# A change to a kernel

A Trainium2 kernel in Tile. Each change is traced through the code before it is run; then its result is given, and at the end why.

## The inputs

From the reference program:

~~~python
D_MODEL = 1024
BATCH = 1
SEQ = 1024
DEPTH = 1
RET_HEADS = 4
RET_DK = 256
RET_DV = 512
RET_CHUNK = 128
RET_QK_W = RET_HEADS * RET_DK
RET_V_W = RET_HEADS * RET_DV
ATT_GROUPS = ((128, 1), (512, 4), (2048, 16))
N_ATT_GROUPS = len(ATT_GROUPS)
ATT_HEADS_PER_GROUP = 4
ATT_HEAD_DIM = 128
ATT_GROUP_W = ATT_HEADS_PER_GROUP * ATT_HEAD_DIM
N_ATT_HEADS = N_ATT_GROUPS * ATT_HEADS_PER_GROUP
REL_BUCKETS = 32
REL_MAX_DIST = 2048
D_FF = 4 * D_MODEL
N_BRANCHES = 2
RMS_EPS = 1e-6
GN_EPS = 1e-5
ROPE_BASE = 10000.0
IN_SIZES = ([RET_QK_W, RET_QK_W, RET_V_W, RET_V_W]
            + [ATT_GROUP_W] * (3 * N_ATT_GROUPS)
            + [D_MODEL] * N_BRANCHES)
IN_COLS = sum(IN_SIZES)
IN_OFFSETS = [sum(IN_SIZES[:i + 1]) for i in range(len(IN_SIZES) - 1)]
kernel_name = "hybrid_retention_dilated_attn_block"
_drawn_inputs = setup_inputs
def setup_inputs(seed: int = 0) -> dict:
    key = jax.random.key(seed)
    ks = jax.random.split(key, 18)
    nrm = jax.random.normal
    f32 = jnp.float32
    return {
        "x": nrm(ks[0], (BATCH, SEQ, D_MODEL), f32),
        "c": nrm(ks[1], (BATCH, D_MODEL), f32),
        "w_ada": nrm(ks[2], (DEPTH, D_MODEL, 6 * D_MODEL), f32) * D_MODEL ** -0.5,
        "b_ada": nrm(ks[3], (DEPTH, 6 * D_MODEL), f32) * 0.02,
        "norm1_g": 1.0 + 0.02 * nrm(ks[4], (DEPTH, D_MODEL), f32),
        "w_in": nrm(ks[5], (DEPTH, D_MODEL, IN_COLS), f32) * D_MODEL ** -0.5,
        "rel_bias": nrm(ks[6], (REL_BUCKETS, N_ATT_HEADS), f32) * 0.5,
        "ret_gn_g": 1.0 + 0.02 * nrm(ks[7], (DEPTH, RET_V_W), f32),
        "ret_gn_b": 0.02 * nrm(ks[8], (DEPTH, RET_V_W), f32),
        "w_ret_out": nrm(ks[9], (DEPTH, RET_V_W, D_MODEL), f32) * RET_V_W ** -0.5,
        "w_att_out": nrm(ks[10], (DEPTH, ATT_GROUP_W, D_MODEL), f32) * ATT_GROUP_W ** -0.5,
        "w_o": nrm(ks[11], (DEPTH, D_MODEL, D_MODEL), f32) * D_MODEL ** -0.5,
        "norm2_g": 1.0 + 0.02 * nrm(ks[12], (DEPTH, D_MODEL), f32),
        "w_ff1": nrm(ks[13], (DEPTH, D_MODEL, D_FF), f32) * D_MODEL ** -0.5,
        "w_ff2": nrm(ks[14], (DEPTH, D_FF, D_MODEL), f32) * D_FF ** -0.5,
        "norm_f_g": 1.0 + 0.02 * nrm(ks[15], (D_MODEL,), f32),
    }
def setup_inputs(seed=0):
    import zlib
    import numpy as np
    out = dict(_drawn_inputs(seed))
    spreads = {}
    factors = {'norm1_g': 5.291,
     'ret_gn_g': 21.418,
     'ret_gn_b': 21.525,
     'norm2_g': 13.749,
     'norm_f_g': 21.063,
     'rel_bias': 14.762}
    for name, (base, spread) in spreads.items():
        noise = np.random.default_rng([zlib.crc32(name.encode()), seed]).standard_normal(out[name].shape)
        drawn = base * np.exp(spread * noise) if base else spread * noise
        out[name] = __import__('jax').numpy.asarray(drawn.astype(out[name].dtype))
    for name, factor in factors.items():
        out[name] = (out[name] * factor).astype(out[name].dtype)
    return out
~~~

## The kernel

This version passes the check below. Parts that the changes do not touch are left out, as marked.

~~~python
import itertools
import math
from contextlib import ExitStack
import numpy as np
import concourse.bass as bass
import concourse.tile as tile
from concourse import mybir
from concourse._compat import with_exitstack
F32 = mybir.dt.float32
F32R = mybir.dt.float32r
AF = mybir.ActivationFunctionType
ALU = mybir.AluOpType
AX = mybir.AxisListType
P = 128
D = 1024
S = 1024
NK = D // P
H = 4
C = 128
NC = S // C
DV = 512
# ... lines 22 to 61 left out
                raw = self.pool.tile([P, 1024], F32, tag="raw", name=f"raw{i}")
# ... lines 63 to 106 left out
def block_kernel(ctx, tc, io, stop=None, dbg=None):
# ... lines 108 to 111 left out
    dram = ctx.enter_context(tc.tile_pool(name="dram", bufs=1, space=bass.MemoryType.DRAM))
    cst = ctx.enter_context(tc.tile_pool(name="cst", bufs=1))
    wraw = ctx.enter_context(tc.tile_pool(name="wraw", bufs=3))
# ... lines 115 to 164 left out
    class Blocks:
# ... lines 166 to 225 left out
        def run(self, items, sums, before=lambda q, n: None, after=lambda q, n: None, ahead=()):
            items_ahead = lambda i: i + 1 < len(items) and items[i + 1][1] in ahead
            for i, (q, n) in enumerate(items):
                before(q, n)
                self.mm(q, n)
                if n in ahead:
# ... lines 232 to 236 left out
                if n not in ahead:
# ... lines 238 to 249 left out
    decay = right0.tile([P, H * C], F32, name="decay")
# ... lines 251 to 321 left out
        for g in range(3):
            bias_rows(g)
        rs = rstd_of(ss1, "n1", xpool)
        mod1(0)
        nc.vector.tensor_scalar_add(bs1, vec[:, VC_BADA + SC1:VC_BADA + SC1 + NK], 1.0)
        h1_mods(0)
        first["rb"] = [rstd_bcast(rs, 4 * j, 4, f"n1{j}") for j in range(2)]
        prepare(1)
        for j in range(2):
            h1_scale(0, j)
        mod1(1, (SC1,))
        h1_low(0)
        first["lows"].pop(0)()
        mod1(1, (SH1,))
    def bias_rows(g):
        ps = ps_s(f"pb{g}")[:12, :384]
        nc.tensor.matmul(ps, rel[:33], bias_cut(onehot, g)[:33], start=True, stop=True)
        r = bias_cut(rows, g)[:12]
        nc.scalar.copy(r, ps)
    def bias_out(g):
        for a in range(4):
            src = brow_d[g][4 * g + a:4 * g + a + 1]
            nc.sync.dma_start(bias_d[g][a], src.to_broadcast([P, 384]))
    def mod1(k, parts=(SC1, SH1)):
        for i in parts:
            i += k
            t = early[i]
            nc.vector.scalar_tensor_tensor(t, t, 1.0, cb, op0=ALU.mult, op1=ALU.mult, accum_out=mods[:, i:i + 1])
    def mod_prep(i):
        def prep(raw):
            nc.vector.scalar_tensor_tensor(raw, raw, 1.0, cb, op0=ALU.mult, op1=ALU.mult,
                                           accum_out=mods[:, i:i + 1])
            nc.vector.tensor_add(mods[:, i:i + 1], mods[:, i:i + 1], vec[:, VC_BADA + i:VC_BADA + i + 1])
        return prep
    def mod_load(i):
        return io["w_ada"][i], mod_prep(i)
    def h1_mods(k):
        sh = mods[:, SH1 + k:SH1 + k + 1]
        nc.vector.tensor_add(sh, sh, vec[:, VC_BADA + SH1 + k:VC_BADA + SH1 + k + 1])
        nc.vector.scalar_tensor_tensor(a1[:, k:k + 1], mods[:, SC1 + k:SC1 + k + 1], bs1[:, k:k + 1],
                                       vec[:, VC_N1 + k:VC_N1 + k + 1], op0=ALU.add, op1=ALU.mult)
    def h1_scale(k, j=None):
        ts = slice(0, S) if j is None else slice(512 * j, 512 * j + 512)
        t = xt[k][:, ts]
        nc.vector.scalar_tensor_tensor(t, t, a1[:, k:k + 1], rb1 if j is None else first["rb"][j],
                                       op0=ALU.mult, op1=ALU.mult)
        nc.scalar.activation(hh[k][:, ts], t, AF.Identity, bias=mods[:, SH1 + k:SH1 + k + 1])
    def h1_low(k):
        nc.vector.scalar_tensor_tensor(hl[k], xt[k], mods[:, SH1 + k:SH1 + k + 1], fv(hh[k]),
                                       op0=ALU.add, op1=ALU.subtract)
    def proj_mm(ps, w, ks=range(NK)):
        outs = ps if isinstance(ps, list) else [ps[:, 0, :], ps[:, 1, :]]
        for k in ks:
            mm3(outs, wk(w, k), hx[k], k == 0, k == NK - 1)
    def proj_gen(ps, w):
        for k in range(NK):
            proj_mm(ps, w, [k])
            yield
    def at(gen, n, call):
        for i, _ in enumerate(gen):
            if i == n:
                call()
            yield
    def drain(gen):
        for _ in gen:
            pass
    def weave(main, n, fill, m, lag=0, rest=True):
        done = 0
        for i, _ in enumerate(main):
            while i >= lag and done * (n - lag) < (i + 1 - lag) * m:
                next(fill, None)
                done += 1
        if rest:
            drain(fill)
    ret_ctx = ExitStack()
    R = {}
    def open_ret():
        x_ctx.close()
        R["p"] = ret_ctx.enter_context(tc.tile_pool(name="ret", bufs=1, reuse_waits="tile"))
        R["state"] = R["p"].tile([P, 2, DV], F32, name="state")
# ... lines 402 to 408 stand in the diff
    WN = ("11", "12", "22", "s1", "s2", "s3", "s4")
    wv_d = {n: [dram.tile([P, 1024], F32, name=f"wrv{n}{j}") for j in range(4)] for n in WN}
    ws_d = {n: [dram.tile([P, 1024], F32, name=f"wro{n}{j}") for j in range(4)] for n in WN}
    WB = {"s1": 2, "s3": 2, "11": 0, "12": 1, "22": 3}
    copies = [(d, src, n, j) for d, src in ((wv_d, "w_rv"), (ws_d, "w_ret_out"))
              for ns in (("s1", "s3"), ("11",), ("12",), ("22",)) for j in range(4) for n in ns]
    def copy_block():
        if copies:
            d, src, n, j = copies.pop(0)
            nc.sync.dma_start(d[n][j], io[src][WB[n], j])
            if n == "s3":
                quarter_sums(d, io[src], j)
    def quarter_sums(d, src, j):
        s1, s2, s3, s4 = (d[f"s{i}"][j] for i in (1, 2, 3, 4))
        def add(out, x):
            nc.gpsimd.dma_start(out, x, accum_op=ALU.add, max_dma_last_dim=8192)
        add(s1, src[3, j])
        add(s3, src[0, j])
        nc.gpsimd.dma_start(s2, s1)
        add(s2, src[0, j])
        nc.gpsimd.dma_start(s4, s2)
        add(s4, src[1, j])
    def dma_sum(out, x, y):
        flat = lambda t: t.rearrange("p a b -> p (a b)").rearrange("p (a b) -> p a b", b=2048)
        nc.gpsimd.dma_start(flat(out), flat(x))
        nc.gpsimd.dma_start(flat(out), flat(y), accum_op=ALU.add, max_dma_last_dim=8192)
    def gn_signs():
        for i, v in enumerate((VC_GNG, VC_GNB)):
            nc.vector.tensor_copy(gnv[i][:, :16], vec[:, v:v + 16])
            nc.vector.tensor_scalar_mul(gnv[i][:, 16:], vec[:, v:v + 16], -1.0)
    def result_sums():
        b11, b12, b21, b22 = (y_d[:, i] for i in range(4))
        dma_sum(yt_d["t1"], b11, b12)
        dma_sum(yt_d["t3"], b12, b22)
        dma_sum(yt_d["t2"], yt_d["t1"], b22)
        dma_sum(yt_d["t4"], yt_d["t2"], b21)
    hd = {}
    NG = H * NC
    qk_d = [dram.tile([P, 4, S], F32, name=f"qkd{h}") for h in range(H)]
    v_d = [dram.tile([P, NC, 2, DV], F32, name=f"vd{h}") for h in range(H)]
    def fetch(i):
        h, c = divmod(i, NC)
        if i > 1:
            hd["qk", i] = R["p"].tile([P, 4, C], F32, tag="qk", bufs=4, name=f"qk{h}{c}")
        elif i == 0:
            t = whl.tile([P, 1024], F32, tag="wl", name="qk01").rearrange("p (a b c) -> p a b c", a=2, b=4)
            for j in range(2):
                hd["qk", j] = t[:, j]
                nc.sync.dma_start(t[:, j], qk_d[0][:, :, j * C:(j + 1) * C])
        if i > 1:
            nc.sync.dma_start(hd["qk", i], qk_d[h][:, :, c * C:(c + 1) * C])
        if i > 0:
            v = R["p"].tile([P, 2, DV], F32R, tag="V", bufs=4, name=f"v{h}{c}")
        else:
            v = whl.tile([P, 1024], F32R, tag="wh", name="v00").rearrange("p (a b) -> p a b", a=2)
        hd["v", i] = v
        nc.sync.dma_start(fv(v), v_d[h][:, c])
    def flat(ps):
        return ps.rearrange("p a b -> p (a b)")
# ... lines 468 to 474 stand in the diff
        nc.scalar.copy(t[:, 0], src)
        nc.gpsimd.tensor_sub(t[:, 1], src, fv(t[:, 0]))
        hd["j", i] = t
    def s_kt(i):
        p = R["p"]
        g = i
        h, c = divmod(g, NC)
        t = hd["j", g]
        ps = ps_s(f"sT{h}{c}")
        for i in range(2):
            nc.tensor.matmul(ps[:, :2 * C], t[:, 0, 2 + i, :], t[:, :, i, :], start=i == 0, stop=False,
                             skip_group_check=True)
            nc.tensor.matmul(ps[:, :C], t[:, 1, 2 + i, :], t[:, 0, i, :], start=False, stop=i == 1,
                             skip_group_check=True)
        pk = ps_s(f"kT{h}{c}", (P, 2, P)) if c < NC - 1 else None
        if pk is not None:
            for i in range(2):
                nc.tensor.transpose(pk[:, i, :], hd["qk", g][:, 2 + i], ident)
        sm = p.tile([P, C], F32, tag="sm", bufs=1, name=f"sm{h}{c}")
        smh = p.tile([P, C], F32R, tag="smh", bufs=2, name=f"smh{h}{c}")
        sml = p.tile([P, C], F32R, tag="sml", bufs=2, name=f"sml{h}{c}")
        nc.scalar.copy(sm, ps[:, :C])
        nc.vector.tensor_add(sm, sm, ps[:, C:2 * C])
        nc.vector.tensor_mul(sm, sm, decay[:, h * C:(h + 1) * C])
        nc.scalar.copy(smh, sm)
        nc.vector.tensor_sub(sml, sm, fv(smh))
        hd["s", g] = (smh, sml)
        if pk is not None:
            kd = ct[:, CS_KDEC + h:CS_KDEC + h + 1]
            kh = p.tile([P, 2, P], F32R, tag="kh", bufs=1, name=f"kh{h}{c}")
            kl = p.tile([P, 2, P], F32R, tag="kl", bufs=1, name=f"kl{h}{c}")
            nc.scalar.mul(kh, pk, kd)
            nc.vector.scalar_tensor_tensor(flat(kl), flat(pk), kd, fv(flat(kh)), op0=ALU.mult, op1=ALU.subtract)
            hd["k", g] = (kh, kl)
    def on_T(h, c):
        po = ps_s(f"oT{h}{c}", (P, 4, P))
        on = hd["o", h, c]
        if c == 0:
            hd["on", h] = [etile(f"on{h}{e}") for e in range(4)]
        for e in range(4):
            nc.tensor.transpose(po[:, e, :], on[:, e * P:(e + 1) * P], ident)
        for e in range(4):
            nc.scalar.copy(hd["on", h][e][:, c * C:(c + 1) * C], po[:, e, :])
    def u_final(h, es=range(4)):
        for e in es:
            i = h * 4 + e
            t = hd["on", h][e]
            for hf in range(2):
                neg = 16 if hf == i % 2 else 0
                b = t[:, 512 * hf:512 * hf + 512]
                nc.scalar.activation(b, b, AF.Identity, scale=gnv[0][:, neg + i:neg + i + 1],
                                     bias=gnv[1][:, neg + i:neg + i + 1])
            nc.vector.tensor_mul(t, t, hd["srg", h, e])
            nc.sync.dma_start(y_d[:, 2 * (i % 2):2 * (i % 2) + 2, i // 2], t.rearrange("p (t x) -> p t x", t=2))
    def normed(g):
        h, c = divmod(g, NC)
        po, ba, gr = hd["o", h, c]
        nb = R["p"].tile([P, 1], F32, tag="nb", bufs=2, name=f"nb{h}{c}")
        nc.vector.scalar_tensor_tensor(nb, ba[:, 0:1], -1.0, gr, op0=ALU.mult, op1=ALU.mult)
        on = R["p"].tile([P, DV], F32, tag="on", bufs=2, name=f"onm{h}{c}")
        nc.scalar.activation(on, po, AF.Identity, scale=gr, bias=nb)
        hd["o", h, c] = on
    def chunk(h, c, ahead, w=None):
        p = R["p"]
        g = NC * h + c
        if g + 3 < NG:
            fetch(g + 3)
# ... lines 542 to 551 stand in the diff
        st, sh, sl = R["state"], R["sh"], R["sl"]
        if c < NC - 1:
            kh, kl = hd["k", g]
            kv = ps_mm(f"kv{h}{c}")
# ... lines 556 to 562 stand in the diff
            nc.vector.tensor_copy(flat(st), flat(kv))
# ... lines 564 to 574 stand in the diff
            for i in range(2):
                mm3([po], (t[:, 0, i, :], t[:, 1, i, :]), [(sh[:, i, :], sl[:, i, :])], i == 0, False)
        mm3([po], hd["s", g], [(vh, vl)], c == 0, True)
# ... lines 578 to 587 stand in the diff
        nc.vector.bn_stats(bn, po)
        nc.vector.bn_aggr(ba, bn)
        nc.vector.tensor_add(gr, ba[:, 1:2], ct[:, CS_EPS + h:CS_EPS + h + 1])
        nc.gpsimd.tensor_tensor(gr, gr, mhalf[:, 0:1], op=ALU.pow)
        hd["o", h, c] = po, ba, gr
        if c % 4 == 3:
            hd["srg", h, c // 4] = etile(f"srg{h}{c // 4}")
            nc.scalar.activation(hd["srg", h, c // 4], flat(hd["rgp"]), AF.Silu)
        if h > 0 and 1 < c < 6:
            u_final(h - 1, (c - 2,))
    def wsplit(ap):
        return ap, split_w
    va_d = [dram.tile([S, 512], F32, name=f"vad{g}") for g in range(3)]
    aq_d = {(p, g, a): dram.tile([P, S], F32, name=f"aqd{p}{g}{a}") for p in range(2) for g in range(3) for a in range(2)}
    h12_d = [dram.tile([P, 2, 512], F32, name=f"h12d{m}") for m in range(4)]
    av = {}
    def av_k(g, k, w):
        ws = slice((k % 2) * 512, (k % 2) * 512 + 512)
        if k == 0:
            av[g] = [ps_s(f"av{g}{c}") for c in range(NC)]
        if g == 0:
            parts = ((hh, 0), (hl, 0), (hh, 1)) if k == 0 else ((hh, 1), (hh, 0), (hl, 0))
            groups = (parts[:1], parts[1:2], parts[2:]) if k == 0 else (parts[:2], parts[2:])
        else:
            parts = ((hh, 1), (hh, 0), (hl, 0))
            groups = (parts,)
        for group in groups:
            for c in range(NC):
                for x, j in group:
                    nc.tensor.matmul(av[g][c], x[k][:, c * C:(c + 1) * C], w[j][:, ws], start=k == 0 and (x, j) == parts[0],
                                     stop=k == NK - 1 and (x, j) == parts[2], skip_group_check=True)
        for c in range(NC) if k == NK - 1 else ():
            if c % 2 == 0:
                t = x4(f"avo{g}{c}")
            o = t[:, DV * (c % 2):DV * (c % 2) + DV]
            nc.scalar.copy(o, av[g][c])
            nc.sync.dma_start(va_d[g][c * C:(c + 1) * C], o)
    def split_first(raw):
        hi = whl.tile([P, 1024], F32R, tag="wh", name=raw.name + "h")
        lo = whl.tile([P, 1024], F32R, tag="wl", name=raw.name + "l")
        nc.scalar.copy(hi, raw)
        first["lows"].append(lambda: nc.vector.tensor_sub(lo, raw, fv(hi)))
        return hi, lo
    split_first.weight = True
    def av_first(kk):
        def body(ahead, w):
            for k in (2 * kk, 2 * kk + 1):
                if k == 0:
                    for j, rb in enumerate(first["rb"]):
                        nc.scalar.copy(rb1[:, 512 * j:512 * j + 512], rb)
                if k % 2 == 0:
                    ahead(1)
                if k + 1 < NK:
                    h1_mods(k + 1)
                    h1_scale(k + 1)
                    if first["lows"]:
                        first["lows"].pop(0)()
                        h1_low(k + 1)
                        if k + 2 < NK:
                            mod1(k + 2)
                    elif k + 2 < NK:
                        mod1(k + 2, (SC1,))
                        h1_low(k + 1)
                        mod1(k + 2, (SH1,))
                    else:
                        h1_low(k + 1)
                if k in (6, 7):
                    avb_split(k - 6)
                av_k(0, k, w)
                if k == 3:
                    first["release"]()
                if k == 4:
                    for g in range(3):
                        nc.sync.dma_start(brow_d[g], bias_cut(rows, g)[:12])
                    avb_load(0)
                    avb_load(1)
                    for j in range(2):
                        avb_fetch(4, j)
                if k == 5:
                    for j in range(2):
                        avb_sum(j, "s1")
                    avb_load(2)
                    avb_load(3)
                if k == NK - 1:
                    for m in range(4):
                        nc.sync.dma_start(h12_d[m][:, 0], fv(hh[2 * m][:, 512:]))
                        nc.sync.dma_start(h12_d[m][:, 1], fv(hl[2 * m][:, 512:]))
                    sh = mods[:, SH1:SH1 + NK].rearrange("p (m j) -> p m j", j=2)
                    nc.vector.tensor_sub(dsh1, sh[:, :, 0], sh[:, :, 1])
        return body
    XA = {}
    for m in range(4):
        XA["11", m] = hh[2 * m][:, :512], hl[2 * m][:, :512]
# ... lines 681 to 735 left out
        raw = AB["w", i, j] = cs[:, j] if n == "s3" else x4(f"abr{n}{j}")
# ... lines 737 to 742 left out
        if j is not None and ABSEQ[m] in ("s1", "s2", "s4"):
# ... lines 744 to 747 left out
        nc.scalar.activation(hi, raw, AF.Copy, scale=sign)
# ... lines 749 to 753 left out
        if j is not None and ABSEQ[m] in ("s1", "s2"):
# ... lines 755 to 771 left out
    def avb_post(i, p):
# ... lines 773 to 793 left out
        nc.sync.dma_start(va_d[int(blk[0])][c * C:(c + 1) * C], r1 if n == "s4" else r2)
    def av_blocks(ahead):
# ... lines 796 to 836 left out
            r = wraw.tile([P, 1024], F32, tag="raw", name=f"wa{q}{part}")
        nc.sync.dma_start(r, src[2 * i + part - 1])
        BA.raw[q, part] = r
# ... lines 840 to 847 left out
    def a_out(q, n, x, y=None):
# ... lines 849 to 866 left out
        if n in ("12", "21"):
            if pair[0] == "g":
                dst = gate_d[GATES[2 * pair[1] + i]]
            elif pair[0] == "s":
                dst = srg_d[pair[1]][i]
# ... lines 872 to 889 left out
    srg_d = [[dram.tile([P, S], F32, name=f"srgd{h}{i}") for i in range(2)] for h in range(H)]
    gate_d = [dram.tile([P, S], F32, name=f"gated{i}") for i in range(16)]
    BA = Blocks("qa", XA, ["x"] * 4 + ["wh", "wl"] * 3, lambda kind: True, a_place, a_two, a_temps, a_out)
    def queries_keys(ahead):
# ... lines 894 to 923 left out
        values(ahead)
# ... lines 925 to 973 left out
            t = wraw.tile([P, 2, DV], F32R, tag="raw", name=f"vo{i}{p}")
# ... lines 975 to 991 left out
    def values(ahead):
# ... lines 993 to 995 left out
        for i, (hp, n) in enumerate(VSEQ):
# ... lines 997 to 1000 left out
            for p in range(4):
# ... lines 1002 to 1017 left out
                if i == last - 1 and p in (1, 2):
                    jit_qk(p - 1)
                if i == last - 1 and p == 3:
                    ahead(2)
# ... lines 1022 to 1036 left out
    for h in range(H):
        for c in range(NC):
            steps.add((lambda h, c: lambda ahead, *w: chunk(h, c, ahead, *w))(h, c),
# ... lines 1040 to 1259 left out
        pl = p.tile([P, 512], F32R, tag="ptl", bufs=3, name=f"ptl{pair}{g}{a}{bank[0]}")
        nc.scalar.copy(ph[:, :n], pt[:, :n])
        nc.vector.tensor_sub(pl[:, :n], pt[:, :n], fv(ph[:, :n]))
        return ph, pl
    def pv_mm(g, a, bank, pt, acc, seen):
        ph, pl = pt
        runs = []
        for i, (q, half, k) in enumerate(bank):
            if runs and runs[-1][2] == k and q == runs[-1][1] + runs[-1][3] and q % 4 != 0:
                runs[-1][3] += 1
            else:
                runs.append([i, q, k, 1])
        for i, q, k, n in runs:
            cs = slice(i * 128, (i + n) * 128)
            bk = q // 4
            o = acc[:, bk, (q % 4) * 128:(q % 4 + n) * 128]
            v = (vblk(g, k, a, 0), vblk(g, k, a, 1))
            first = bk not in seen
            seen.add(bk)
            nc.tensor.matmul(o, v[1], ph[:, cs], start=first, stop=False, skip_group_check=True)
            nc.tensor.matmul(o, v[0], pl[:, cs], start=False, stop=False, skip_group_check=True)
            nc.tensor.matmul(o, v[0], ph[:, cs], start=False, stop=True, skip_group_check=True)
    def pv_end(pair, g, a, acc):
        f = flat(acc)
        sumt = A["P", 0, a][:, :1024]
        if g == 0:
            nc.scalar.copy(sumt, f)
        else:
            r = 4 * g
            sv = sumt.rearrange("p (i r) -> p r i", r=r)
            nc.vector.tensor_add(sv, f.rearrange("p (r i) -> p r i", r=r), sv)
        if g == 2:
            h = 2 * pair + a
            ah = A["r1"].tile([P, S], F32R, tag="att", bufs=8, name=f"ah{h}")
            al = A["r1"].tile([P, S], F32R, tag="att", bufs=8, name=f"al{h}")
            nc.scalar.copy(ah, sumt)
            nc.vector.tensor_sub(al, sumt, fv(ah))
            A["att", h] = (ah, al)
    def pv(pair, *groups):
        items = [(g, a, bank) for g in groups for a in range(2) for bank in PT[g]]
        accs = {}
        queue = []
        def mm(g, a, bank, pt):
            if (g, a) not in accs:
                accs[g, a] = (ps_mm(f"pv{pair}{g}{a}"), set())
            pv_mm(g, a, bank, pt, *accs[g, a])
            if bank is PT[g][-1]:
                pv_end(pair, g, a, accs[g, a][0])
                return True
            return False
        for item in items:
            if item[2] is PT[item[0]][0]:
                del A["scaled", item[0], item[1]]
            queue.append((*item, pv_tr(pair, *item)))
            yield item is items[2]
            if len(queue) == 3:
                yield mm(*queue.pop(0))
        for item in queue:
            yield mm(*item)
    def weave_pv(main, n, pair, *groups):
        parts, waits = sum(4 * len(PT[g]) for g in groups), 2 * len(groups) + 1
        heavy = max(1.0, (parts - waits) / max(1, n - waits))
        total = parts + waits * (heavy - 1)
        done = share = 0
        for wait in pv(pair, *groups):
            share += heavy if wait else 1
            while done * total < share * n:
                next(main, None)
                done += 1
        drain(main)
    combos = [(g, a) for g in (1, 2, 0) for a in range(2)]
    def att_step(pair, i):
        g, a = combos[i]
        def body(*args):
            ps = ps_mm(f"ak{pair}{i}")
            gen = proj_gen(ps, args[-1])
            if i == len(combos) - 1:
                v_fetch(pair, 0)
            if i > 0:
                last = combos[i - 1]
# ... lines 1340 to 1349 stand in the diff
                result_sums()
                open_att()
                args[0](3)
            else:
                weave_pv(at(gen, 0, lambda: v_split(0, 2)), NK - 1, 0, 2)
            if i == 0:
                A["st"] = A["p"].tile([P, 3, 8, 4], F32, tag="st", name=f"st{pair}")
                bias_load(pair)
            k_split(pair, g, a, ps)
            if i > 0:
                scores_end(pair, *last)
                if last[1] == 1:
                    stats_out(pair, last[0])
        return body
    def cover_step(pair, n):
        i = COVER[pair][n]
        def body(*args):
            ps = ps_mm(f"gate0{i}")
            gen = proj_gen(ps, args[-1])
            if n == 0:
                v_fetch(pair, 1)
                weave(gen, 6, scores_gen(pair, *combos[-1]), len(SB[0]), lag=2, rest=False)
                drain(gen)
                scores_end(pair, *combos[-1])
                weights(pair)
                for a in range(2):
                    pscale(0, a)
            elif n == 1:
                drain(at(gen, 4, lambda: v_split(pair, 0)))
            elif n == 2:
                v_fetch(pair, 2)
                gen = at(gen, 3, lambda: (args[0](3), v_split(pair, 1)))
                weave_pv(gen, NK - 1, pair, 0)
                for a in range(2):
                    pscale(1, a)
            else:
                weave_pv(at(gen, 3, lambda: [pscale(2, a) for a in range(2)]), NK - 1, pair, 1)
            if n > 1:
                t = A["r1"].tile([P, S], F32, tag="att", bufs=8, name=f"g0{i}s")
            else:
                t = ring(f"g0{i}s", F32)
            nc.scalar.activation(t, flat(ps), AF.Sigmoid)
            nc.sync.dma_start(gate_d[i], t)
        return body
    for pair in range(2):
        for i, (g, a) in enumerate(combos):
            steps.add(att_step(pair, i),
                      [wsplit(io["w_ak"][g * 4 + 2 * pair + a])] +
                      ([(aq_d[pair, *combos[i - 1]], q_prep(pair, *combos[i - 1]))] if i > 0 else []),
                      manual=i == pair == 0)
        for n in range(len(COVER[pair])):
            more = [(aq_d[pair, *combos[-1]], q_prep(pair, *combos[-1]))] if n == 0 else []
            steps.add(cover_step(pair, n), more + [wsplit(io["w_gate"][len(COVER[0]) * pair + n])], manual=n == 2)
    G = {}
    gate_ctx = ExitStack()
    mh_ctx = ExitStack()
    def gate_step(w):
        ps = ps_mm("gate9")
        gen = at(proj_gen(ps, w), 2, lambda: v_split(1, 2))
        gen = at(gen, 3, lambda: [pscale(2, a) for a in range(2)])
        weave_pv(gen, NK - 1, 1, 1, 2)
        att_ctx.close()
        G["p"] = gate_ctx.enter_context(tc.tile_pool(name="gates", bufs=1, side="right", reuse_waits="tile"))
        t = G["p"].tile([P, S], F32, tag="g1", bufs=8, name="g11")
        nc.scalar.activation(t, flat(ps), AF.Sigmoid)
        G[1, 1] = t
        for j in (0, 2, 3):
            gate_load(1, j)
        open_mh()
    def gate_load(b, j):
        G[b, j] = G["p"].tile([P, S], F32, tag=f"g{b}", bufs=8, name=f"g{b}{j}")
        nc.sync.dma_start(G[b, j], gate_d[8 * b + j])
    steps.add(gate_step, [wsplit(io["w_gate"][len(COVER[0] + COVER[1])])])
    def open_mh():
        hpool_ctx.close()
        G["mh"] = mh_ctx.enter_context(tc.tile_pool(name="mh", bufs=1, reuse_waits="tile"))
        nc.vector.scalar_tensor_tensor(a2, mods[:, SC2:SC2 + NK], 1.0, vec[:, VC_N2:VC_N2 + NK],
                                       op0=ALU.add, op1=ALU.mult)
        G["mp"] = mh_ctx.enter_context(tc.tile_pool(name="mp", bufs=1, reuse_waits="tile"))
        sh = mods[:, SH2:SH2 + NK].rearrange("p (m j) -> p m j", j=2)
# ... lines 1430 to 1432 left out
    def k4_mm(ps, w, f, xs, ks=range(4)):
        for k in ks:
# ... lines 1435 to 1565 left out
    def ret_out(ahead):
# ... lines 1567 to 1569 left out
        for i, (n, c) in enumerate(RSEQ):
# ... lines 1571 to 1577 left out
            for p in range(4):
# ... lines 1579 to 1591 left out
                if i == len(RSEQ) - 1:
# ... lines 1593 to 1597 left out
                    if p == 1:
                        ahead(1)
# ... lines 1600 to 1622 left out
    def wo_step(hf, f):
        def body(w):
# ... lines 1625 to 1635 left out
            ks = (0, 2, 4, 6, 1, 3, 5, 7)
            for k in ks:
# ... lines 1638 to 1654 left out
    def h2_first(ks):
# ... lines 1656 to 1658 left out
        for k in ks:
# ... lines 1660 to 1667 left out
        if ks[-1] == NK - 1:
# ... lines 1669 to 1682 left out
            t = wraw.tile([P, 1024], F32, tag="raw", name=f"w1r{q}{part}")
# ... lines 1684 to 1686 left out
        BF.raw[q, part] = t
# ... lines 1688 to 1730 left out
    def x_split(name, m, src, pool, tag, bufs, k=None):
# ... lines 1732 to 1743 left out
    def ff1(ahead):
# ... lines 1745 to 1829 left out
        late = {(0, "22"): (0, 0), (1, "22"): (1, 0), (2, "11"): (0, 1), (2, "12"): (1, 1)}
        late.update({(q + 1, n): (q, part) for q in range(2, 4 * NS) for part, n in enumerate(("11", "s1"))})
        def after(q, n):
            if (q, n) in late:
                a_sums(*late[q, n])
# ... lines 1835 to 1936 left out
    def ff2_blocks(ahead):
        for i, (c, n) in enumerate(SEQ):
# ... lines 1939 to 1950 left out
            for p in range(4):
# ... lines 1952 to 1959 left out
                if i == len(SEQ) - 1 and p == 1:
                    b_flush()
                    ahead(1)
# ... lines 1963 to 2089 left out
def _constants():
# ... lines 2091 to 2096 left out
    decay = np.zeros((P, H * C), f)
    cst[:, CS_ID:CS_ID + P] = np.eye(P, dtype=f)
    i = np.arange(C, dtype=np.float64)
    for h in range(H):
        lg = math.log(GAMMA[h])
        decay[:, h * C:(h + 1) * C] = \
            np.where(i[None, :] >= i[:, None], np.exp(-lg * (i[:, None] + 1)), 0.0) / 16.0
        cst[:, CS_KDEC + h] = np.exp(lg * (C - 1 - i)) / 16.0
# ... lines 2105 to 2171 left out
~~~

## The check

Each version is built for the chip and then run in the instruction-level simulator with its race detector on. The run must end, and the outputs must be finite and agree with the reference within bounds. A version can fail by a data race, a semaphore race, a deadlock, NaN or inf, wrong values, a read of memory that it has not written, or a refusal by the build. The simulator fills memory that was never written with NaN and refuses most reads of bytes that still belong to an earlier tile. Tile gives a tile its slot at its first write; tiles of one tag take their slots in the order in which the code first writes them, while other ready work may be reordered; a deadlock over slots is found when the kernel is built.

## Change 1, to the kernel above

~~~diff
--- before.py
+++ after.py
@@ -402,7 +402,7 @@
         R["sh"] = R["p"].tile([P, 2, DV], F32R, name="stateh")
         R["sl"] = R["p"].tile([P, 2, DV], F32R, name="statel")
     def etile(name, dt=F32):
-        return R["p"].tile([P, 1024], dt, tag="E", bufs=12, name=name)
+        return R["p"].tile([P, 1024], dt, tag="E", bufs=11, name=name)
     y_d = dram.tile([P, 4, 8, 512], F32, name="y")
     yt_d = {n: dram.tile([P, 8, 512], F32, name=f"y{n}") for n in ("t1", "t2", "t3", "t4")}
     YB = ("11", "12", "21", "22")
@@ -468,7 +468,7 @@
     def jit_qk(i):
         src = hd["qk", i]
         if i > 1:
-            t = R["p"].tile([P, 2, 4, C], F32R, tag="j", bufs=2, name=f"j{i}")
+            t = R["p"].tile([P, 2, 4, C], F32R, tag="j", bufs=3, name=f"j{i}")
         else:
             t = whl.tile([P, 1024], F32R, tag=("wh", "wl")[i], name=f"j{i}")
             t = t.rearrange("p (a b c) -> p a b c", a=2, b=4)
@@ -542,10 +542,13 @@
         if c % 4 == 0:
             hd["rgw"] = w
             hd["rgp"] = ps_mm(f"rg{h}{c}")
-        if c in (4, 5):
-            hd["srg", h, c - 2] = etile(f"srg{h}{c - 2}")
-            nc.sync.dma_start(hd["srg", h, c - 2], srg_d[h][c - 4])
+        if c in (6, 7):
+            hd["srg", h, c - 4] = etile(f"srg{h}{c - 4}")
+            nc.sync.dma_start(hd["srg", h, c - 4], srg_d[h][c - 6])
+        if g + 2 < NG:
+            jit_qk(g + 2)
         ks = range(2 * (c % 4), 2 * (c % 4) + 2)
+        late = int(c % 4 > 0)
         if g == 0:
             proj_mm(hd["rgp"], hd["rgw"], ks)
         vh, vl = hd["v", g][:, 0], hd["v", g][:, 1]
@@ -556,7 +559,7 @@
             for i in range(2):
                 mm3([kv[:, i]], (kh[:, i, :], kl[:, i, :]), [(vh, vl)], True, True)
         if g > 0:
-            proj_mm(hd["rgp"], hd["rgw"], ks[:1])
+            proj_mm(hd["rgp"], hd["rgw"], ks[:late])
         if g > 1:
             on_T(*divmod(g - 2, NC))
         if c == 0:
@@ -564,11 +567,11 @@
         elif c < NC - 1:
             nc.vector.scalar_tensor_tensor(flat(st), flat(st), float(GAMMA[h] ** C), flat(kv),
                                            op0=ALU.mult, op1=ALU.add)
-        ahead(2)
         if g + 1 < NG:
             s_kt(g + 1)
         if g > 0:
             normed(g - 1)
+        ahead(2)
         po = ps_s(f"o{h}{c}")
         if c > 0:
             t = hd["j", g]
@@ -578,10 +581,8 @@
         if c < NC - 1:
             nc.scalar.copy(flat(sh), flat(st))
             nc.vector.tensor_sub(flat(sl), flat(st), fv(flat(sh)))
-        if g + 2 < NG:
-            jit_qk(g + 2)
         if g > 0:
-            proj_mm(hd["rgp"], hd["rgw"], ks[1:])
+            proj_mm(hd["rgp"], hd["rgw"], ks[late:])
         bn = p.tile([P, 6], F32, tag="bn", bufs=2, name=f"bn{h}{c}")
         ba = p.tile([P, 2], F32, tag="ba", bufs=2, name=f"ba{h}{c}")
         gr = p.tile([P, 1], F32, tag="gr", bufs=2, name=f"gr{h}{c}")
@@ -1340,10 +1341,10 @@
                 weave(gen, NK, scores_gen(pair, *last), len(SB[last[0]]), lag=2)
             elif pair == 0:
                 args[0](1, True)
+                normed(NG - 1)
                 for _ in range(4):
                     next(gen)
                 on_T(H - 1, NC - 2)
-                normed(NG - 1)
                 on_T(H - 1, NC - 1)
                 drain(gen)
                 u_final(H - 1)
~~~

### Trace

1. Hunks in order.
 - `etile`: tag "E" goes from 12 to 11 slots, each [P,1024] F32.
 - `jit_qk`: tag "j" goes from 2 to 3 slots, each [P,2,4,C] F32R.
 - `chunk` head: the `srg_d` loads into E tiles move from c = 4, 5 to c = 6, 7. `jit_qk(g + 2)` moves to the front, and `late = int(c % 4 > 0)` appears.
 - Early `proj_mm` takes `ks[:late]`, the late one `ks[late:]` (PSUM tile `rgp`).
 - `ahead(2)` moves behind `s_kt(g + 1)` and `normed(g - 1)`.
 - The old `jit_qk(g + 2)` near the end goes.
 - `att_step`: `normed(NG - 1)` moves before the four `next(gen)` and `on_T(H - 1, NC - 2)`.

2. Space. An E tile is 1024*4 = 4096 bytes per partition; a j tile is 2*4*128*4 = 4096 bytes. One slot is given up and one added, in the same pool `R["p"]`, so the pool keeps its size.

3. Tag "j". At chunk g the code now writes j[g+2] while j[g] is still read by `mm3([po], (t[:, 0, i, :], ...` and j[g+1] is read by `s_kt(g + 1)`. That is three live tiles, and bufs=3. At g=0, j0 and j1 lie in `whl`, and j2 takes the first "j" slot. At g=2, j4 is the third tile of the tag, beside j2 and j3. At g=3, j5 needs j2's slot, last read in chunk 2. At g=30, `g + 2 < NG` is false, since NG = 32. Two slots would not have fitted this order without waiting; three do.

4. Source of the moved `jit_qk`. It reads `hd["qk", g+2]`, fetched by `fetch(g + 3)` in chunk g-1. For g=0 the source is qk2, whose fetch stands in omitted lines; the old code also read it inside chunk 0, before any fetch of index 2 in `chunk`, so that name exists by then. The split uses ACT and `nc.gpsimd.tensor_sub` on SBUF operands, as it did.

5. The "qk" ring has 4 slots. At chunk g the live tiles run from qk[g+1], transposed in `s_kt(g + 1)`, to qk[g+3]. Reading qk[g+2] earlier only frees it no later.

6. Projection split. `ks = range(2*(c%4), 2*(c%4)+2)`.
 - c=0 with g=8: late=0, so `ks[:0]` is empty and `ks[0:]` gives k=0, 1, with start at k=0.
 - c=1: k=2 early, k=3 late.
 - c=3: k=6 early, k=7 late, with stop at `k == NK - 1`.
 - g=0: `proj_mm(hd["rgp"], hd["rgw"], ks)` covers both, and the other two calls are guarded by `g > 0`.
 Each k is issued once, in order, before the Silu at c%4==3 reads `rgp`.

7. PSUM slot order from that split. At c=4 kv was first written before rgp, and still is: the kv `mm3` precedes any `proj_mm` when g > 0. The earlier rgp was released by the Silu of c=3. No `ps_mm` first write changes its rank. Among `ps_s` tiles the order remains on_T's po, then sT and kT, then o; `jit_qk` and `normed` create none.

8. `ahead(2)` later. Its callback body is left out. What shows is that the last reads of `rgw` (`ks[late:]`) stood after it before and stand after it now. `s_kt` and `normed`, which it now follows, use "sm", "smh", "sml", "kh", "kl", "nb" and "on", and wait on nothing that prefetch supplies. No printed wait is inverted here.

9. E tiles, the real question: does any moment need more than 11? Per head h: on[h] takes 4 at c=2 (`on_T(*divmod(g - 2, NC))` with c-2 = 0). srg[h,0] comes at c=3, srg[h,2] at c=6, srg[h,3] and srg[h,1] at c=7. `u_final(h - 1, (c - 2,))` consumes pair e at c = 2..5. At c=7 of head 0 the live count is 4 on plus 4 srg = 8. At head 1, c=2, on[1][0..3] bring it to 12 before `u_final(0, (0,))`, which the code places at the end of the same chunk. So on[1][3] finds no free slot at its place in program order. Delaying the srg loads does not lower this peak.

10. Is that a deadlock? The blocked instruction is `nc.scalar.copy(hd["on", h][e][:, ...], po[:, e, :])` with e=3. The tiles that can free a slot are on[0][0] and srg[0,0], both last read in `u_final(0, (0,))`. Its inputs: on[0][0] had its last columns written by `on_T(0, 7)` in chunk 9 (c=1), and srg[0,0] by the Silu at head 0, c=3. The two `AF.Identity` activations work in place, `tensor_mul` is in place, and the DMA goes to `y_d`. None needs a new E slot, a PSUM slot, or on[1][3]. This work is therefore ready, and ready work may be scheduled ahead of the waiting copy. The multiply releases srg[0,0], and the copy proceeds. The schedule that results is one linear order, so the in-order ACT and DVE queues form no cycle.

11. First-write order of tag E afterwards: on[1][3], then srg[1,0] at c=3, srg[1,2], srg[1,3], srg[1,1]. No tile needed by `u_final(0, 0)` ranks after on[1][3], so the ordering rule does not close a loop. on_T's PSUM tile is held slightly longer, but `u_final` uses no PSUM. Heads 2 and 3 repeat this with the same counts. After c=2 the live count falls: at c=3, ten remain before srg[1,0] comes.

12. Does the wait protect the old bytes? The slot is reused only after all accessors of its tile, so the copy is ordered behind the multiply, or behind the DMA to `y_d`. No race follows.

13. srg timing. srg[h,2] and srg[h,3] are read by `u_final(h, (2,))` and `(3,)` at c=4, 5 of the next head, or by `u_final(H - 1)` after chunk 31. Loads at c=6, 7 precede both. Names match: c=6 gives index 2 from `srg_d[h][0]`, c=7 gives 3 from `[1]`, as c=4, 5 did.

14. `normed(NG - 1)` earlier. It reads `hd["o", 3, 7]`, set by chunk 31. It writes "on" tile 31 while tile 30, from `normed(30)` in chunk 31, awaits `on_T(H - 1, NC - 2)`. Tile 29 was transposed by `on_T` in chunk 31. Two live tiles, bufs=2. `on_T(H - 1, NC - 1)` still follows `normed`.

15. Weighing. Arithmetic, indices and names are unchanged, and the pool's bytes are equal. The riskiest new access is the first write of on[h][3] in an 11-slot ring with 12 program-order tiles; it is closed by `u_final(h - 1, (c - 2,))` having only finished inputs. The remaining doubt is a build-time slot deadlock if the scheduler cannot bring that work forward. The expected result is a pass.

Verdict before the run: it passes the check (chance of passing: 77 in 100).

### Result

The version deadlocked.

~~~text
DeadlockException: Deadlock detected!
Tile on13_6250 (needed by I-6258, InstTensorCopy from kernel.py::517) is waiting for a slot of tag 'E' of pool 'ret' (bufs=11); all of that tag's slots are held by on00_5592, on01_5593, on02_5594, on03_5595, on10_6247, on11_6248, on12_6249, srg00_5743, srg01_6063, srg02_5916, srg03_5990.
Tile raw17_6286 (needed by I-6287, InstDMACopy from kernel.py::64) is waiting for a slot of tag 'raw' of pool 'wraw' (bufs=3); all of that tag's slots are held by raw14_6038, raw15_6116, raw16_6199.
Tile o12_6288 (needed by I-6289, InstMatmult from kernel.py::155) is waiting for a slot of tag 's' of pool 'psum2' (bufs=4); all of that tag's slots are held by kT13_6265, o11_6201, oT10_6246, sT13_6260.
If the tiles on a line above must be live at the same time, raise bufs= for their tag or give some of them another tag.
  line 2168, in kernel: with tile.TileContext(nc) as tc:
~~~

## Trying a fix

The message's first line has `on13` waiting for tag 'E', bufs=11, held by `on00` to `on03`, `srg00` to `srg03` and `on10` to `on12`. Step 9 counts these twelve; step 10 wrongly lets `u_final(0, (0,))` run ahead. In chunk (1, 2), `on_T` writes `on13` before the printed `u_final(h - 1, (c - 2,))` frees anything, and that call's activations are ScalarE work behind the blocked copy. The lines for `raw17` and `o12` fit that: `oT10`, `kT13` and `o11` have ScalarE readers. The change's `bufs=11` set it off. A repair can free one E tile in program order before `on13`. Calling `u_final` before `on_T` does so and keeps both new slot counts; twelve slots would enlarge the pool.

~~~diff
--- before.py
+++ after.py
@@ -561,4 +561,6 @@
         if g > 0:
             proj_mm(hd["rgp"], hd["rgw"], ks[:late])
+        if h > 0 and 1 < c < 6:
+            u_final(h - 1, (c - 2,))
         if g > 1:
             on_T(*divmod(g - 2, NC))
@@ -595,6 +597,4 @@
             hd["srg", h, c // 4] = etile(f"srg{h}{c // 4}")
             nc.scalar.activation(hd["srg", h, c // 4], flat(hd["rgp"]), AF.Silu)
-        if h > 0 and 1 < c < 6:
-            u_final(h - 1, (c - 2,))
     def wsplit(ap):
         return ap, split_w
~~~

At c = 2 the eight live E tiles fall to six before four `on` tiles come: ten, within eleven. At c = 3 the count falls from ten to eight, then `srg` for c // 4 = 0 makes nine. The last columns of the old `on` tiles were written in the c = 1 chunk, so inputs are ready. `u_final` takes no PSUM slot. The remaining risk is a fault in left-out prefetch code, hidden behind the first, from the moved `ahead(2)`. Chance of passing: 84 in 100.

The patched version passed the check.

The pass confirms that freeing a pair of E tiles before `on_T` removes the deadlock, and it shows no second fault. It does not prove each moved line alone, and the patched version was not run on a chip. The patch cures the fault and keeps both new slot counts. It gives up one freedom: the `on_T` copies now stand behind the activations of `u_final`. At the printed E writes the count peaks at ten, so no other needs mending. What the raw tiles wait for remains a guess at left-out lines.

## Why change 1 failed

The rule, from the code and the build's message: where a ring is full and `tc.manual_schedule` fixes the order, the work that frees a slot should stand before the write that needs it, above all when both run on one engine. Before the change the ring had as many slots as the code wanted at its peak, so the late place of `u_final` did no harm.

On a chip. The build stops while the instructions are being ordered, so no program exists and nothing reaches a chip.

The trace in hindsight. Step 10 made the deciding error: "This work is therefore ready, and ready work may be scheduled ahead of the waiting copy." That reordering was assumed to reach past a waiting instruction on the same engine and was not checked. The printed lines put both on ScalarE, and between them stand `nc.scalar.copy(sm, ps[:, :C])`, `nc.scalar.mul(kh, pk, kd)` and the activation in `normed`.

On PSUM, step 11 asked only whether `u_final` needs it. It noted that the tile of `on_T` is held longer, but did not follow this to the later matmul that needs a slot of the same tag.

The conclusions of steps 11 and 15 rest on step 10 and fall with it. The counts of eight and twelve in step 9 and the first-write order in step 11 hold.

To carry over. When a change lowers a tag's `bufs=` or keeps more of its tiles live, count the live tiles at each first write in code order; if the call that frees a slot stands after the write that needs it, and both run on one engine whose order `tc.manual_schedule` fixes, do not count on the builder to move it forward.
